# A change to a kernel

A Trainium2 kernel in Tile. Each change is traced through the code before it is run; then its result is given, and at the end why.

## The inputs

From the reference program:

~~~python
D_MODEL = 1024
BATCH = 1
SEQ = 1024
DEPTH = 1
DEC_BATCH = 8
DEC_SEQ = 1
PAST_LEN = 1024
PAGE_SIZE = 128
HEAD_DIM = 64
NSA_HEADS = 8
NSA_KV_HEADS = 2
NSA_REP = NSA_HEADS // NSA_KV_HEADS
CMP_LEN = 32
CMP_STRIDE = 16
SEL_LEN = 64
SEL_TOPK = 16
WINDOW = 512
Q_BLOCK = 128
ROPE_THETA = 10000.0
GDN_HEADS = 4
GDN_DK = 128
GDN_DV = 128
CONV_W = 4
GDN_CHUNK = 64
NSA_Q_W = NSA_HEADS * HEAD_DIM
NSA_KV_W = NSA_KV_HEADS * HEAD_DIM
GDN_QK_W = GDN_HEADS * GDN_DK
GDN_V_W = GDN_HEADS * GDN_DV
GDN_CONV_CH = 2 * GDN_QK_W + GDN_V_W
MIX_W = NSA_Q_W + GDN_V_W
IN_W = NSA_Q_W + 6 * NSA_KV_W + 3 * NSA_HEADS + GDN_CONV_CH + GDN_V_W + 2 * GDN_HEADS
_FF_RAW = -(-8 * D_MODEL // 3)
D_FF = -(-_FF_RAW // 256) * 256
NEG = -1e30
SEL_BONUS = 1e4
EPS = 1e-6
kernel_name = 'hybrid_nsa_gdn_decode_step'
F32 = jnp.float32
_drawn_inputs = setup_inputs
def setup_inputs(seed: int = 0) -> dict:
    key = jax.random.key(seed)
    ks = jax.random.split(key, 20)
    n_pages = PAST_LEN // PAGE_SIZE
    n_pool = DEC_BATCH * n_pages * 5 // 4
    w_buf = min(WINDOW, PAST_LEN)
    G, dh = NSA_KV_HEADS, HEAD_DIM
    nrm = jax.random.normal
    page_table = jax.random.permutation(ks[0], n_pool)[:DEC_BATCH * n_pages].reshape(DEC_BATCH, n_pages).astype(jnp.int32)
    return {
        'x_prompt': nrm(ks[1], (BATCH, SEQ, D_MODEL), F32),
        'x_sample': nrm(ks[2], (DEC_BATCH, DEC_SEQ, D_MODEL), F32),
        'cache_nsa_kv': nrm(ks[3], (DEPTH, n_pool, PAGE_SIZE, 4, G, dh), F32),
        'cache_nsa_win': nrm(ks[4], (DEPTH, DEC_BATCH, w_buf, 2, G, dh), F32),
        'state_gdn_S': 0.1 * nrm(ks[5], (DEPTH, DEC_BATCH, GDN_HEADS, GDN_DK, GDN_DV), F32),
        'state_gdn_conv': nrm(ks[6], (DEPTH, DEC_BATCH, CONV_W - 1, GDN_CONV_CH), F32),
        'page_table': page_table,
        'norm_mix': 1.0 + 0.02 * nrm(ks[7], (DEPTH, D_MODEL), F32),
        'w_in': nrm(ks[8], (DEPTH, D_MODEL, IN_W), F32) * D_MODEL ** -0.5,
        'nsa_cmp_pe': 0.1 * nrm(ks[9], (DEPTH, 2, CMP_LEN, dh), F32),
        'nsa_cmp_w': nrm(ks[10], (DEPTH, 2, CMP_LEN, dh, dh), F32) * (CMP_LEN * dh) ** -0.5,
        'gdn_conv_w': 0.5 * nrm(ks[11], (DEPTH, CONV_W, GDN_CONV_CH), F32),
        'gdn_a_log': jnp.log(jax.random.uniform(ks[12], (DEPTH, GDN_HEADS), F32, 1.0, 16.0)),
        'gdn_dt_bias': jnp.log(jnp.expm1(jax.random.uniform(ks[13], (DEPTH, GDN_HEADS), F32, 0.001, 0.1))),
        'gdn_norm': 1.0 + 0.02 * nrm(ks[14], (DEPTH, GDN_DV), F32),
        'w_out': nrm(ks[15], (DEPTH, MIX_W, D_MODEL), F32) * MIX_W ** -0.5,
        'norm_ffn': 1.0 + 0.02 * nrm(ks[16], (DEPTH, D_MODEL), F32),
        'w_gate_up': nrm(ks[17], (DEPTH, D_MODEL, 2 * D_FF), F32) * D_MODEL ** -0.5,
        'w_down': nrm(ks[18], (DEPTH, D_FF, D_MODEL), F32) * D_FF ** -0.5,
        'norm_final': 1.0 + 0.02 * nrm(ks[19], (D_MODEL,), F32),
    }
def setup_inputs(seed=0):
    import zlib
    import numpy as np
    out = dict(_drawn_inputs(seed))
    spreads = {}
    factors = {'gdn_norm': 6.652, 'norm_ffn': 4.133, 'norm_final': 2.824}
    for name, (base, spread) in spreads.items():
        noise = np.random.default_rng([zlib.crc32(name.encode()), seed]).standard_normal(out[name].shape)
        drawn = base * np.exp(spread * noise) if base else spread * noise
        out[name] = __import__('jax').numpy.asarray(drawn.astype(out[name].dtype))
    for name, factor in factors.items():
        out[name] = (out[name] * factor).astype(out[name].dtype)
    return out
~~~

## The kernel

This version passes the check below. Parts that the changes do not touch are left out, as marked.

~~~python
from contextlib import ExitStack
from itertools import chain
import numpy as np
import concourse.bass as bass
import concourse.tile as tile
from concourse import mybir
from concourse._compat import with_exitstack
F32 = mybir.dt.float32
F32R = mybir.dt.float32r
BF = mybir.dt.bfloat16
I32 = mybir.dt.int32
AF = mybir.ActivationFunctionType
OP = mybir.AluOpType
AX = mybir.AxisListType
D = 1024
T = 1024
NB = 8
NT = T + NB
CH = 344
FF = 2816
EPS = 1e-6
NEG = -1e30
PSUM = bass.MemoryType.PSUM
DRAM = bass.MemoryType.DRAM
ID, ONE, UIN, GSM, C2S, SEL, IDX, GE = 0, 128, 256, 384, 512, 528, 544, 560
BM, SB, MD, MW, MC, CW = 561, 565, 568, 696, 824, 1336
def _constants():
    i = np.arange(128)
    c = np.zeros((128, CW), np.float32)
    c[:, ID:ID + 128] = np.eye(128)
    c[:, ONE:ONE + 128] = 1.0
    c[:, UIN:UIN + 128] = i[:, None] <= i[None, :]
    c[:, GSM:GSM + 128] = (i[:, None] // 4) == (i[None, :] // 4)
    n, s = np.arange(63)[:, None] * 16, np.arange(16)[None, :] * 64
    c[:63, C2S:C2S + 16] = (n < s + 64) & (n + 32 > s)
    for g in range(2):
        c[:, SEL + 8 * g:SEL + 8 * g + 8] = (i[:, None] // 32 + 4 * g) == np.arange(8)[None, :]
    c[:, IDX:IDX + 14] = np.arange(1, 15)[None, :]
    c[:, GE] = i >= 31
    r = np.arange(48)
    c[64:112, BM:BM + 4] = (r[:, None] % 16) // 4 == np.arange(4)[None, :]
    c[64:112, SB:SB + 3] = r[:, None] // 16 == np.arange(3)[None, :]
    c[:, MD:MD + 128] = np.where(i[None, :] > i[:, None], NEG, 0.0)
    c[:, MW:MW + 128] = np.where(i[None, :] < i[:, None], NEG, 0.0)
    for b in range(8):
        end = np.arange(64)[None, :] * 16 + 31
        c[:, MC + 64 * b:MC + 64 * b + 64] = np.where(end > 128 * b + i[:, None], NEG, 0.0)
    inv = (10000.0 ** (-np.arange(32) * 2.0 / 64)).astype(np.float32)
    pos = np.minimum(np.arange(NT), T).astype(np.float32)
    ang = (pos[:, None] * inv[None, :]).astype(np.float64)
    co, si = np.cos(ang).astype(np.float32), np.sin(ang).astype(np.float32)
    rope = np.concatenate([co, co, si, -si], axis=1)
    return c, rope
def _ap(a, off, pat):
    return bass.AP(tensor=a.tensor, offset=a.offset + off, ap=[list(p) for p in pat])
class InOrder:
    def __init__(self, tc, engine):
        self.tc, self.engine = tc, engine
    def __getattr__(self, name):
        op = getattr(self.engine, name)
        def issue(*args, **kw):
            i = op(*args, **kw)
            self.tc.keep_in_program_order(i)
            return i
        return issue
# ... lines 66 to 72 stand in the diff
    xp = A['x_prompt'][0]
    xs = A['x_sample'].rearrange("b t d -> (b t) d")
    w_in = A['w_in'][0]
    kv_p = kv_p.rearrange("l b s k g d -> (l b s) (k g d)")
    win_p = win_p.rearrange("l b s k g d -> (l b s) (k g d)")
    kv_s = kv_s.rearrange("l b s k g d -> (l b s) (k g d)")
    win_s = win_s.rearrange("l b s k g d -> (l b) s (k g d)")
    win_c = A['cache_nsa_win'].rearrange("l b s k g d -> (l b) s (k g d)")
    def pool(name, bufs=1, side="left", space=None):
        kw = {"space": space} if space is not None else {"side": side}
        return tc.tile_pool(name=name, bufs=bufs, reuse_waits="tile", **kw)
    dram = ctx.enter_context(tc.tile_pool(name="dram", bufs=1, space=DRAM))
    con = ctx.enter_context(pool("con"))
    q_scr = dram.tile([T, 512], F32, name="q_scr")
    w_scr = dram.tile([512, 256], F32, name="w_scr")
    c_scr = dram.tile([12, 128, T], F32, name="c_scr")
    z_scr = dram.tile([4, 128, T], F32, name="z_scr")
    u_scr = dram.tile([128, 32, 128], F32, name="u_scr")
    k_scr = dram.tile([8, 128, 2560], F32, name="k_scr")
    x_scr = dram.tile([2, 128, 32, 32], F32, name="x_scr")
    x2_scr = dram.tile([8, 128, 4, 128], F32, name="x2_scr")
    h_scr = dram.tile([8, 128, NT], F32, name="h_scr")
    g_scr = dram.tile([22, 128, NT], F32, name="g_scr")
    m_scr = dram.tile([D, NT], F32, name="m_scr")
    psg_stack = ctx.enter_context(ExitStack())
    psg = psg_stack.enter_context(tc.tile_pool(name="psg", bufs=2, space=PSUM))
    ps_now, ps_bufs = [None], {}
    ALIAS = {"mm": "X", "tp": "S", "gd": "g"}
    def bank(tag="mm"):
        tag = ALIAS.get(tag, tag) if tag not in ps_bufs else tag
        if tag == "g":
            return psg.tile([128, 512], F32, name="g", bufs=2)
        return ps_now[0].tile([128, 512], F32, name=tag, bufs=ps_bufs[tag])
    def psum_phase(p, **bufs):
        ps_now[0] = p
        ps_bufs.clear()
        ps_bufs.update(bufs)
    def schedule(*streams):
        clock = 0.0
        live = [[0.0, None, g] for g in streams]
        while live:
            free = [x for x in live if x[1] is None or x[1]()]
            ready = [x for x in free if x[0] <= clock]
            x = ready[0] if ready else min(free, key=lambda x: x[0])
            clock, x[1] = max(clock, x[0]), None
            step = next(x[2], live)
            if step is live:
                live.remove(x)
            elif callable(step):
                x[1] = step
            else:
                clock += step[0]
                x[0] = clock + step[1]
    def split(h, l, src):
        S.copy(h, src)
        V.tensor_tensor(l, src, h.bitcast(F32), op=OP.subtract)
    class Stores(list):
        def __init__(self, dma=None):
            self.dma = dma or send
        def flush(self):
            while self:
                self.dma(*self.pop(0))
        def put(self, dst, src):
            self.append((dst, src))
    def bc(col, n):
        return col.to_broadcast([col.shape[0], n])
    K = con.tile([128, MD], F32, name="K")
    ident, ones, uinc = K[:, ID:ID + 128], K[:, ONE:ONE + 128], K[:, UIN:UIN + 128]
# ... lines 141 to 152 left out
    be = mp.tile([128, 9, 4], F32, name="be")
# ... lines 154 to 157 left out
    G.dma_start(a_b, _ap(A['gdn_a_log'], 0, [[0, 128], [1, 4]]))
    G.dma_start(d_b, _ap(A['gdn_dt_bias'], 0, [[0, 128], [1, 4]]))
    G.dma_start(nw, _ap(A['gdn_norm'], 0, [[1, 128], [1, 1]]))
# ... lines 161 to 190 left out
    def conv_channels(start, pc, xh, xl):
# ... lines 192 to 194 left out
        for q in range(3):
            st = pc.tile([28, 512], F32, name="lt")
            c4 = slice(512 * q, 512 * q + 512)
            ld(st[:24], A['state_gdn_conv'].rearrange("l b j c -> (l b j) c")[:, c4])
            ld(st[24:28], A['gdn_conv_w'].rearrange("l j c -> (l j) c")[:, c4])
            for m in range(4):
                tr(pv[:, 4 * q + m], st[:, 128 * m:128 * m + 128], ident[:28, :28])
# ... lines 202 to 228 left out
        for q in range(3):
            p = bank("tp")
            for m in range(4):
                tr(p[:11, 128 * m:128 * m + 128], last[:, 4 * q + m], ident)
# ... lines 233 to 236 left out
        ld(conv_s[0, :, 0:2], A['state_gdn_conv'][0, :, 1:3])
# ... lines 238 to 245 left out
        G.tensor_tensor(wl, raw, wh.bitcast(F32), op=OP.subtract)
# ... lines 247 to 254 left out
    def in_proj(left):
# ... lines 256 to 261 left out
        def load(px, ts):
            out = []
            for t in ts:
# ... lines 265 to 267 left out
                out.append((n, c0, x))
# ... lines 269 to 289 left out
        def raw_weights(cols, ks):
            out = []
            for k in ks:
# ... lines 293 to 297 left out
                out.append(raw)
            return out
        def weights(pw, cols, ncol, loaded=None):
            wh, wl = [], []
            for k in range(8):
# ... lines 303 to 308 left out
                wh.append(h)
                wl.append(l)
# ... lines 311 to 395 left out
        raws.append(first.enter_context(pool("nr", 2, "right")))
        pw = first.enter_context(pool("nw", 2, "right"))
        with pool("px", 2) as px:
            c_rope = A['c_rope'][:T].rearrange("(t p) c -> p t c", p=128)
            xt = load(px, (0,))
            ld(K[:, :128], A['c_f32'][:, :128])
            g8 = px.tile([8, 128], F32, name="g8", bufs=1)
            ld(g8, A['norm_mix'].rearrange("l (k p) -> (l k) p", p=128))
# ... lines 404 to 406 left out
            tr(p[:, :8], g8, ident[:8, :8])
# ... lines 408 to 413 left out
            ld(K[:, 128:], A['c_f32'][:, 128:MD])
            xt += load(px, (4, 5))
            ld(rope[:, 2:8], c_rope[:, 2:8])
            ld(rope[:NB, 8], A['c_rope'][T:])
            xt += load(px, (6, 7, 8))
            tmp = px.tile([128, 768], F32, name="masktmp", bufs=1)
            ld(tmp, A['c_f32'][:, MD:])
# ... lines 421 to 431 left out
        def rest(start):
            raws.append(left.enter_context(pool("nr", 2, "right")))
# ... lines 434 to 471 left out
        V.tensor_scalar(be, be, 1.0, None, op0=OP.add)
# ... lines 473 to 488 left out
    def sumsq(gw, pv, tag):
# ... lines 490 to 492 left out
        V.tensor_reduce(out=ss, in_=sq, op=OP.add, axis=AX.X)
        V.tensor_scalar(ss, ss, EPS, None, op0=OP.add)
        return rsqrt(gw, ss, [128, 4], tag)
    def prepare_first(gw, c):
# ... lines 497 to 500 left out
        p = four(lambda o, h: tr(o.bitcast(F32R), k_[:, h], identr), "g")
# ... lines 502 to 512 left out
        G.affine_select(out=dc, in_=dc, compare_op=OP.is_ge, fill=0.0, base=0,
                        pattern=[[0, 4], [1, 128]], channel_multiplier=-1)
        yield 0.9, 0.5
        return pk, kn
    def prepare_second(gw, out, c, pk, kn):
        ke, kg, kT, dc, eg = (pk[:, n] for n in range(5))
        p = four(lambda o, h: tr(o, kn[:, h], ident), "g")
# ... lines 520 to 548 left out
    def double_blocks(gw):
        zeroed, out = [], Stores(nc.sync.dma_start)
        for n in range(2):
            X = [gw.tile([128, 8, 128], F32, name=f"X{a}{n}", bufs=1) for a in ("a", "t")]
            Us = [gw.tile([128, 8, 128], F32, name=f"U{a}{n}", bufs=1) for a in range(2)]
            zeroed.append(X + Us)
# ... lines 555 to 607 left out
    def gdn_scan(start):
        yield lambda: "z" in start
        with pool("gs", 2) as gw:
# ... lines 611 to 614 left out
            for c in range(8):
                S0, S1 = Sst[c % 2], Sst[(c + 1) % 2]
                kg, qg, aq, zt, WT, u = pre
# ... lines 618 to 640 left out
                late = yield from scan_output(gw, out, c, qg, aq, vn, S0, zt)
# ... lines 642 to 645 left out
    def scan_prelude(gw, c):
# ... lines 647 to 653 left out
        ke, kg, kT, aq, qg = (pk[:, n] for n in range(5))
# ... lines 655 to 658 left out
        p = four(lambda o, h: tr(o.bitcast(F32R), v_[:, h], identr), "tp")
# ... lines 660 to 662 left out
        p = four(lambda o, h: tr(o.bitcast(F32R), q_[:, h], identr), "tp")
# ... lines 664 to 668 left out
        if c:
            WT = gw.tile(HB, F32, name="WT", bufs=1)
# ... lines 671 to 673 left out
        else:
            WT = None
# ... lines 676 to 680 left out
        V.tensor_tensor(aq, p, aq, op=OP.mult)
        G.tensor_tensor(qg, q_, qg, op=OP.mult)
        yield 0.9, 0.0
        return kg, qg, aq, zt, WT, u
    def scan_output(gw, out, c, qg, aq, vn, S0, zt):
        def outp(o, h):
            if c:
                mm(o, lhsT=qg[:, h], rhs=S0[:, h], start=True, stop=False)
            mm(o, lhsT=aq[:, h], rhs=vn[:, h], start=not c, stop=True)
# ... lines 690 to 694 left out
        V.tensor_reduce(out=os_, in_=sq, op=OP.add, axis=AX.X)
# ... lines 696 to 702 left out
        def late():
            S.activation(zt, zt, AF.Silu)
            p = four(lambda oo, h: tr(oo, o[:, h], ident), "tp")
# ... lines 706 to 708 left out
    def compress_setup(pool):
        cw = pool.tile([128, 2, 8, 2, 64], F32, name="cmp_w")
        for src in range(2):
            for hf in range(2):
                ld(cw[:, src, :, hf], _ap(A['nsa_cmp_w'], src * 32 * 4096 + hf * 16 * 4096,
                                          [[64, 128], [2 * 4096, 8], [1, 64]]))
        pe = pool.tile([32, 128], F32, name="cmp_pe")
        ld(pe, _ap(A['nsa_cmp_pe'], 0, [[128, 32], [1, 128]]))
        p = bank("g")
        tr(p[:, :32], pe, ident[:32, :32])
# ... lines 719 to 727 left out
        S.copy(sh[0:64], p[64:128, 1:4:2])
        S.copy(sh[64:128], p[0:64, 0:4:2])
        V.tensor_tensor(cst[0:64], p[0:64, 0:4:2], sh[0:64], op=OP.add)
        V.tensor_tensor(cst[64:128], p[64:128, 1:4:2], sh[64:128], op=OP.add)
        return cw, cst
    def compress(pool, cw, cst, kt2, s0, ns):
        cvt = pool.tile([128, ns, 64], F32, name="cvt")
        V.memset(cvt[:, :, 63], 0.0)
        for src in range(2):
            for g in range(2):
                p = bank("g")
                pv = p[:, :64 * ns].rearrange("p (s n) -> p s n", n=64)
                for i in range(8):
                    mm(pv, lhsT=cw[:, src, i].rearrange("p h e -> p (h e)"), rhs=kt2[:, 2 * src + g, :, i, :],
                       start=i == 0, stop=i == 7)
                sh = pool.tile([128, ns, 64], F32, name="csh")
                a, b = slice(64 * g, 64 * g + 64), slice(64 - 64 * g, 128 - 64 * g)
                dst = cvt if src else sv['ckt'][:, s0:s0 + ns]
                S.copy(sh[a], pv[b])
                if g == 0:
                    V.scalar_tensor_tensor(dst[a, :, 0:63], pv[a, :, 0:63], cst[a, src:src + 1], sh[a, :, 1:64],
                                           op0=OP.add, op1=OP.add)
                else:
                    V.scalar_tensor_tensor(dst[a, :, 0:63], pv[a, :, 1:64], cst[a, src:src + 1], sh[a, :, 0:63],
                                           op0=OP.add, op1=OP.add)
                yield 1.7, 0.0
        p = bank("g")
        for s in range(ns):
            tr(p[:64, 128 * s:128 * s + 128], cvt[:, s], ident)
        S.copy(sv['cvn'][:, s0:s0 + ns], p[:64, :128 * ns].rearrange("p (s e) -> p s e", s=ns))
    def pairs_to_columns(pool, kt2, s, j, g_rows):
        p = bank("g")
        for x in range(4):
            o = p[:, 128 * x:128 * x + 128]
            if g_rows.dtype == F32R:
                tr(o.bitcast(F32R), g_rows[:, x], identr)
            else:
                tr(o, g_rows[:, x], ident)
        S.copy(kt2[:, :, s, :, 16 * j:16 * j + 16], p.rearrange("p (x n i) -> p x i n", x=4, i=8))
    def compress_prompt(pool, cw, cst):
        kt2 = pool.tile([128, 4, 1, 8, 64], F32, name="kt2p")
        for j in range(4):
            raw = pool.tile([128, 2, 4, 64], F32, name="cpr")
            ld(raw.rearrange("p l x d -> p l (x d)"),
               kv_p[256 * j:256 * j + 256, 0:256].rearrange("(p l) c -> p l c", l=2))
            cp = pool.tile([128, 4, 2, 64], F32, name="cpc")
            (S.copy if j % 2 else V.tensor_copy)(cp.rearrange("p x l d -> p l x d"), raw)
            pairs_to_columns(pool, kt2, 0, j, cp.rearrange("p x l d -> p x (l d)"))
            yield 0.85, 0.3
        yield from compress(pool, cw, cst, kt2, 0, 1)
    def mixers(tail):
        with pool("mid") as mid, pool("psb", space=PSUM) as ps:
            psum_phase(ps, S=3, X=2, O=1)
            rest = front()
            ckt_, cvn_, gsc_ = (mid.tile(sh, F32, name=n) for sh, n in
                                (([128, 9, 64], "ckt"), ([64, 9, 128], "cvn"), ([128, 8, 24], "gsc")))
            V.memset(ckt_[:, :, 63], 0.0)
            sv.update(ckt=ckt_, cvn=cvn_, gsc=gsc_)
            cw, cst = compress_setup(mid)
            def attention_main():
                yield lambda: "gdn" in start and "nat2" in start
                with pool("at", 2) as at:
                    with pool("ac", 1) as tmp:
                        yield from compress_prompt(tmp, cw, cst)
                    with pool("as", 1) as tmp:
                        for g in range(2):
                            start["stack", g] = yield from attention_stacks(at, tmp, g)
                    yield lambda: "nat" in start
# ... lines 796 to 806 stand in the diff
        with pool("lg", 1, "left") as lg:
            neg = lg.tile([128, 8, 24], F32, name="neg")
            V.tensor_scalar(neg, gab[:, :8, :24], -1.0, None, op0=OP.mult)
            V.tensor_copy(sv['gsc'].rearrange("p i (g b h) -> p i g h b", g=2, b=3),
                          softplus(lg, neg, [128, 8, 24]).rearrange("p i (g h b) -> p i g h b", g=2, b=3))
        yield from gdn_prepare(start)
        yield from gdn_scan(start)
        start.update(gdn=1)
        yield lambda: "free" in start and done["C"] >= 1
        yield from sample_gdn()
        yield from sample_attention(cw, cst)
        hT = start["hT"] = residual_tiles(tail.enter_context(pool("ht", 1, "right")))
        rn = start["rn"] = tail.enter_context(pool("rn", 1, "right")).tile([128, 9], F32, name="rn")
        with pool("rs", 1, "right") as op:
            yield from residual(op, hT)
        op = start["op"] = tail.enter_context(ExitStack())
        op = start["oq"] = start["op"].enter_context(pool("oq", 1, "right"))
        for c in range(2):
            last = max(u for u, (i, g) in enumerate(UNITS) if i < 3 * c + 3)
            yield from out_proj(op, hT, c, lambda: done["W"] > last)
            for _ in norm_stats(op, hT, rn, c):
                pass
        start["last"] = ([out_weights(op, m) for m in range(2)], out_mix(op, 2, (4, 5, 6, 7)),
                         [out_raw(op, m) for m in (2, 3)])
# ... lines 831 to 837 stand in the diff
            done["Q"] += 1
            yield 0.3, 0.0
    def attention_maxima(start, done):
        for u, (i, g) in enumerate(UNITS):
            yield lambda: "aw" in start and done["Q"] > u and done["F"] >= u - 1
            start["n", u] = yield from score_maxima(start["aw"], start["stack", g], start[u], g, i)
            done["A"] += 1
    def attention_offsets(start, done):
        for u, (i, g) in enumerate(UNITS):
            yield lambda: done["A"] > u
            yield from offset_rows(start["aw"], *start["n", u], start[u][1], g, i)
            done["F"] += 1
    def attention_values(start, done):
        for u, (i, g) in enumerate(UNITS):
            yield lambda: done["F"] > u and done["P"] >= u - 0
            start["o", u] = yield from values_unit(start["aw"], start["stack", g], start[u], g, i)
            done["C"] += 1
    def attention_post(start, done):
        for u, (i, g) in enumerate(UNITS):
            yield lambda: done["C"] > u
            store = write_unit(start["aw"], start["o", u], g, i)
            done["P"] += 1
            yield 0.0, 2.0
            store()
            done["W"] += 1
        done["P"] += 1
    sv = {}
    def attention_stacks(at, aw, g):
        st = {}
        gs = slice(64 * g, 64 * g + 64)
        for br, nm in ((1, "s"), (2, "w")):
            kn = aw.tile([128, 8, 64], F32, name="kn_a", bufs=2)
            vn = at.tile([128, 8, 64], F32, name=f"v{nm}")
            kl = at.tile([128, 1024], F32R, name=f"k{nm}l")
            for x, o in ((kn, (256 if br == 1 else 0) + 64 * g), (vn, (384 if br == 1 else 128) + 64 * g)):
                for k, sc in ((0, kv_p[:512] if br == 1 else w_scr), (4, kv_p[512:] if br == 1 else win_p)):
                    ld(x[:, k:k + 4], sc[:, o:o + 64].rearrange("(t p) d -> p t d", p=128))
            G.memset(kl[64:128].bitcast(F32), 0.0)
            (S.copy if g else V.tensor_copy)(kl[64:112], bc(K[64:112, SB + br:SB + br + 1], 1024))
            h2 = aw.tile([128, 8, 2, 64], F32R, name="kh2")
            l2 = aw.tile([128, 8, 64], F32R, name="kl2")
            S.copy(h2, kn[:, :, None].to_broadcast([128, 8, 2, 64]))
            V.tensor_tensor(l2, kn, h2[:, :, 0].bitcast(F32), op=OP.subtract)
            kh = at.tile([128, 1024], F32R, name=f"k{nm}h")
            yield 0.0, 1.0
            for x, n, dst in ((h2.rearrange("p t a d -> p t (a d)"), 128, kh), (l2, 64, kl)):
                for t4 in range(2):
                    p = bank("S").bitcast(F32R)
                    for t in range(4):
                        tr(p[:n, 128 * t:128 * t + 128], x[:, 4 * t4 + t], identr)
                    (S.copy if t4 else V.tensor_copy)(dst[:n, 512 * t4:512 * t4 + 512], p[:n].bitcast(F32))
                    yield 0.43, 0.2
            st.update({nm + "v": vn, nm + "h": kh, nm + "l": kl})
        kh = at.tile([128, 64], F32R, name="kch")
        kl = at.tile([128, 64], F32R, name="kcl")
        G.memset(kl[64:128].bitcast(F32), 0.0)
        ck = sv['ckt'][gs, 0]
        S.copy(kh[0:64], ck)
        S.copy(kh[64:128], ck)
        V.tensor_tensor(kl[0:64], ck, kh[gs].bitcast(F32), op=OP.subtract)
        V.tensor_copy(kl[64:112], bc(K[64:112, SB:SB + 1], 64))
        st.update(ch=kh, cl=kl, cv=sv['cvn'][:, 0:1, gs])
        return st
    def load_queries(aw, g, i):
        t0 = slice(128 * i, 128 * i + 128)
        qn = aw.tile([128, 4, 64], F32, name="qn")
        ld(qn, q_scr[t0, 256 * g:256 * g + 256].rearrange("p (h d) -> p h d", d=64))
        q2 = aw.tile([128, 4, 2, 64], F32R, name="q2")
        S.mul(q2[:, :, 0], qn, 0.125)
        V.scalar_tensor_tensor(q2[:, :, 1], qn, 0.125, q2[:, :, 0].bitcast(F32), op0=OP.mult, op1=OP.subtract)
        qt = aw.tile([128, 512], F32R, name="qt_a", bufs=3)
        qo = aw.tile([128, 512], F32R, name="qo", bufs=3)
        G.memset(qo[64:128].bitcast(F32), 0.0)
        def finish():
            p = bank("S").bitcast(F32R)
            for h in range(4):
                tr(p[:, 128 * h:128 * h + 128], q2[:, h].rearrange("p a d -> p (a d)"), identr)
# ... lines 915 to 921 left out
    def score_maxima(aw, st, q, g, i):
        nk, w0, nw_ = window(i)
        md, mw, mc = maskb[:, 0:128], maskb[:, 128:256], maskb[:, 256 + 64 * i:320 + 64 * i]
        qt, qo = q
        nb, sm = (aw.tile([128, 2, 3, 4], F32, name=n) for n in ("nb", "sm"))
        for x, v in ((nb, 3e38), (sm, 0.0)):
            G.memset(x[:, 1] if nk <= 512 else x[:, 1, 0], v)
        for br, nm, n, k0 in ((0, "c", 64, 0), (1, "s", nk, 0), (2, "w", nw_, w0)):
            full = n - n % 512
            pieces = [(a, 512) for a in range(0, full, 512)] + ([(full, n - full)] if n > full else [])
            for y, (a, w) in enumerate(pieces):
                per = min(4, 512 // w)
                for h0 in range(0, 4, per):
                    p = bank("S")
                    pv = p[:, :per * w].rearrange("p (h k) -> p h k", h=per)
                    for h in range(per):
                        hs = slice(128 * (h0 + h), 128 * (h0 + h) + 128)
                        masks = []
                        if br == 0:
                            masks.append((pv[:, h], mc))
                        if br == 2 and a == 0 and i >= 4:
                            masks.append((pv[:, h, 0:128], mw))
                        if br and a + w == n:
                            masks.append((pv[:, h, w - 128:w], md))
# ... lines 946 to 950 left out
                    V.tensor_reduce(out=nb[:, y, br, h0:h0 + per], in_=pv, op=OP.max, axis=AX.X, negate=True)
# ... lines 952 to 956 left out
    def offset_rows(aw, nb, sm, qo, g, i):
        yield 0.0, 1.5
        sh = [128, 12]
        nb, sms = (x.rearrange("p y b h -> p y (b h)") for x in (nb, sm))
        off = aw.tile([128, 112], F32R, name="off")
        G.memset(off[:, 0:64].bitcast(F32), 0.0)
        ov = off[:, 64:112].rearrange("p (x l) -> p x l", l=4)
        b, sm = nb[:, 0], sms[:, 0]
# ... lines 965 to 982 left out
        V.tensor_tensor(sm, sm, pw.bitcast(F32), op=OP.mult)
        s1, t1, z2, r1 = (aw.tile(sh, F32, name=n) for n in ("s1", "t1", "z2", "r1"))
        V.tensor_scalar(s1, sm, 1.0, None, op0=OP.add)
# ... lines 986 to 1005 left out
        tr(p[:112, 0:128], off, identr)
# ... lines 1007 to 1010 left out
    def values_unit(aw, st, q, g, i):
        nk, w0, nw_ = window(i)
        md, mw, mc = maskb[:, 0:128], maskb[:, 128:256], maskb[:, 256 + 64 * i:320 + 64 * i]
        qt, qo = q
# ... lines 1015 to 1021 left out
        def weighted(due):
            for n, pf, v, w in reversed(due):
                x = mm(O[64 * (n % 2):64 * (n % 2) + 64], lhsT=v, rhs=pf[:w], start=n < 2, stop=n > last - 2)
                if n != due[-1][0]:
                    tc.keep_in_program_order(x)
        late = []
        for n, (br, nm, a, w, mask) in enumerate(blocks):
# ... lines 1029 to 1038 left out
            late.append((n, pf, st[nm + "v"][:w, a // 128], w))
# ... lines 1040 to 1057 left out
    def sample_gdn_body(gw):
# ... lines 1059 to 1091 left out
        for b in range(NB):
            s0 = gw.tile([128, 4, 128], F32, name="sg_S", bufs=8)
            ld(s0, A['state_gdn_S'][0, b].rearrange("h k v -> k h v"))
            st.append(s0)
# ... lines 1096 to 1103 left out
        for h in range(4):
            tr(pv[:, h], sr[:, 128 * h:128 * h + 128], ident[:16, :16])
# ... lines 1106 to 1112 left out
        V.tensor_tensor(qk, qk, vn, op=OP.mult)
        V.tensor_tensor(o, o, qk, op=OP.add)
        yield 0.0, 1.0
        out = Stores(nc.sync.dma_start)
        for b in range(NB):
            p = bank("g")
            pb = p.rearrange("p (h v) -> p h v", h=4)
            for h in range(4):
                mm(pb[:, h], lhsT=bc(vn[:, h, b:b + 1], 128), rhs=ident, start=True, stop=True)
            t = gw.tile([128, 4, 128], F32, name="sg_t", bufs=2)
            G.tensor_tensor(st[b], st[b], eg[:, :, b, None].to_broadcast([128, 4, 128]), op=OP.mult)
            V.tensor_tensor(t, pb, k_[:, :, b, None].to_broadcast([128, 4, 128]), op=OP.mult)
            V.tensor_tensor(t, t, st[b], op=OP.add)
            out.flush()
            out.put(S_s[0, b].rearrange("h k v -> k h v"), t)
            yield 0.9, 0.3
        out.flush()
        sq = gw.tile([128, 32], F32, name="sg_sq2", bufs=1)
        of = o.rearrange("p h b -> p (h b)")
        V.tensor_tensor(sq, of, of, op=OP.mult)
        p = bank("g")
        mm(p[:, 0:32], lhsT=ones, rhs=sq, start=True, stop=True)
        ss = gw.tile([128, 32], F32, name="sg_ss2", bufs=1)
        V.tensor_scalar(ss, p[:, 0:32], 1.0 / 128, EPS, op0=OP.mult, op1=OP.add)
        ro = rsqrt(gw, ss, [128, 32], "so")
        V.tensor_tensor(of, of, ro, op=OP.mult)
        S.activation(zs, zs, AF.Silu)
        V.scalar_tensor_tensor(o, o, nw, zs, op0=OP.mult, op1=OP.mult)
        G.dma_start(m_scr[512:1024, T:].rearrange("(h p) b -> p h b", p=128), o)
    def sample_attention(cw, cst):
        with pool("sa", 1, "right") as sa, pool("sw", 2, "right") as sw:
            yield from sample_attention_body(cw, cst, sa, sw)
    def sample_attention_body(cw, cst, sa, sw):
        pt = sa.tile([128, 64], I32, name="pt")
        ld(pt, _ap(A['page_table'], 0, [[0, 128], [1, 64]]))
        io = sa.tile([128, 1], I32, name="io")
        G.iota(io, pattern=[[0, 1]], base=0, channel_multiplier=1)
        iof = sa.tile([128, 1], F32, name="iof")
        V.tensor_copy(iof, io)
        V.tensor_scalar(iof[64:128], iof[64:128], -64.0, None, op0=OP.add)
        ix = sa.tile([128, 32], I32, name="ix")
        for hf in range(2):
            r = slice(64 * hf, 64 * hf + 64)
            V.tensor_scalar(ix[r], pt[r].rearrange("p (j t) -> p j t", t=2)[:, :, hf], 64.0, iof[r],
                            op0=OP.mult, op1=OP.add)
        pool_rows = A['cache_nsa_kv'].rearrange("l n (p t) k g d -> (l n p) (t k g d)", t=2)
        qb = sa.tile([128, NB, 32], F32, name="qb")
        V.memset(qb, 0.0)
        p = bank("g")
        for t in range(4):
            tr(p[:, 8 * t:8 * t + 8], samp[:, 128 * t:128 * t + 128], ident[:8, :8])
        for x, o in ((4, 768), (5, 1024)):
            tr(p[:, 8 * x:8 * x + 8], samp[:, o:o + 128], ident[:8, :8])
        for h in range(8):
            g, r = divmod(h, 2)
            a, b = slice(64 * (h // 4), 64 * (h // 4) + 64), slice(64 * r, 64 * r + 64)
            S.mul(qb[a, :, h], p[b, 8 * g:8 * g + 8], 0.125)
        kn = sa.tile([128, 2, NB], F32, name="knew")
        S.copy(kn, p[:, 32:48].rearrange("p (a b) -> p a b", a=2))
        gt = sa.tile([8, 24], F32, name="sgate")
        S.activation(gt, gab[:8, 8, :24], AF.Exp, scale=-1.0)
        V.tensor_scalar(gt, gt, 1.0, None, op0=OP.add)
        V.reciprocal(gt, gt)
        g_scr = dram.tile([8, 24], F32, name="g_scr")
        G.dma_start(g_scr, gt)
        gr = sa.tile([128, 2, 3], F32, name="gr")
        V.memset(gr, 0.0)
        for b in range(NB):
# ... lines 1181 to 1186 stand in the diff
            vs, kss, kws = [], [], []
            rows = [slice(32 * x, 32 * x + 32) for x in range(4)]
            for b in range(4 * grp, 4 * grp + 4):
                s = b % 2
                if s == 0:
                    kt2 = sw.tile([128, 4096], F32, name="kt2", bufs=1).rearrange(
                        "p (x s i n) -> p x s i n", x=4, s=2, i=8)
                vb = sw.tile([128, 4, 2, 128], F32, name="vb", bufs=4)
                ks = sw.tile([128, 1024], F32, name="ks", bufs=4)
                wk = sw.tile([128, 4, 128], F32, name="wk", bufs=1)
# ... lines 1197 to 1211 stand in the diff
                    for l in range(2):
                        o = 256 * (j % 2) + 128 * l
                        tr(pk[:, o:o + 128].bitcast(F32R), kx[:, l], identr)
                    if j % 2:
                        V.tensor_copy(ks[:, 256 * j - 256:256 * j + 256].rearrange("p (j q l) -> p j l q", j=2, l=2),
                                      pk.rearrange("p (j l q) -> p j l q", j=2, l=2))
                    yield 0.12, 0.5
                    pairs_to_columns(sw, kt2, s, j, cp.rearrange("p x l d -> p x (l d)"))
                    yield 0.25, 0.3
                p = bank("g")
                for j in range(4):
                    tr(p[:, 128 * j:128 * j + 128], wk[:, j], ident)
                kw = sw.tile([128, 512], F32, name="kw", bufs=4)
                V.tensor_copy(kw, p)
                yield 0.85, 0.0
                for l, x in ((vs, vb), (kss, ks), (kws, kw)):
                    l.append(x)
                if s:
                    yield from compress(sw, cw, cst, kt2, b, 2)
            late = sw.tile([128, 4096], F32, name="kt2", bufs=1)
            wvs = [late[:, 1664 + 512 * x:2176 + 512 * x].rearrange("p (j d) -> p j d", j=4) for x in range(4)]
            for x in range(4):
                ld(wvs[x], win_c[4 * grp + x, :, 128:256].rearrange("(p j) c -> p j c", j=4))
            def queries(out, n, rhs):
                for x in range(4):
                    mm(out[rows[x], 0:n], lhsT=qb[:, 4 * grp + x], rhs=rhs(x), start=True, stop=True)
            for o, src in ((0, lambda x: kss[x][:, 0:512]), (512, lambda x: kss[x][:, 512:1024]),
                           (1025, lambda x: kws[x])):
                p = bank("g")
                queries(p, 512, src)
                S.copy(Sc[:, o:o + 512], p)
                yield 1.0, 0.2
            p = bank("g")
            for a in range(2):
                queries(p[:, a:], 1, lambda x: kn[:, a, 4 * grp + x:4 * grp + x + 1])
            queries(p[:, 2:], 63, lambda x: sv['ckt'][:, 1 + 4 * grp + x, 0:63])
            S.copy(Sc[:, 1024:1538:513], p[:, 0:2])
            S.copy(Sc[:, 1538:1601], p[:, 2:65])
            yield 0.5, 3.0
            nb = sw.tile([128, 3], F32, name="snb")
            sm = sw.tile([128, 3], F32, name="ssm")
            def soft(k, a, b):
                V.tensor_reduce(out=nb[:, k:k + 1], in_=Sc[:, a:b], op=OP.max, axis=AX.X, negate=True)
                S.activation(Sc[:, a:b], Sc[:, a:b], AF.Exp, bias=nb[:, k:k + 1], accum_out=sm[:, k:k + 1])
                V.reciprocal(sm[:, k:k + 1], sm[:, k:k + 1])
            soft(0, 1538, 1601)
            V.tensor_scalar(Sc[:, 1538:1601], Sc[:, 1538:1601], sm[:, 0:1], None, op0=OP.mult)
            p = bank("g")
            tr(p[:64, 0:128], Sc[:, 1538:1602], ident)
            pct = sw.tile([64, 128], F32, name="pct", bufs=1)
            S.copy(pct, p[:64, 0:128])
            yield 0.2, 0.8
            p = bank("g")
            mm(p[:, 0:16], lhsT=pct[:63], rhs=K[:63, C2S:C2S + 16], start=True, stop=True)
            t1 = sw.tile([128, 16], F32, name="t1")
            S.copy(t1, p[:, 0:16])
            yield 0.2, 0.6
            p = bank("g")
            mm(p[:, 0:16], lhsT=K[:, GSM:GSM + 128], rhs=t1, start=True, stop=True)
            idx = K[:, IDX:IDX + 14]
            mn = sw.tile([128, 2], F32, name="mn")
            eq = sw.tile([128, 14], F32, name="eq")
            V.tensor_reduce(out=mn[:, 0:1], in_=p[:, 1:15], op=OP.min, axis=AX.X)
            V.scalar_tensor_tensor(eq, p[:, 1:15], mn[:, 0:1], idx, op0=OP.is_equal, op1=OP.mult)
            V.tensor_reduce(out=mn[:, 1:2], in_=eq, op=OP.max, axis=AX.X)
            V.tensor_scalar(eq, idx, mn[:, 1:2], NEG, op0=OP.is_equal, op1=OP.mult)
            sb = Sc[:, 64:960].rearrange("p (n t) -> p n t", t=64)
            V.tensor_tensor(sb, sb, eq[:, :, None].to_broadcast([128, 14, 64]), op=OP.add)
# ... lines 1280 to 1285 left out
            for q in range(4):
                p = bank("g")
                if q < 2:
                    for x in range(4):
                        j, l = divmod(4 * q + x, 2)
                        tr(p[:, 128 * x:128 * x + 128], Sc[:, 256 * j + l:256 * j + 256:2], ident)
                elif q == 2:
                    for x in range(4):
                        tr(p[:, 128 * x:128 * x + 128], Sc[:, 1025 + 128 * x:1153 + 128 * x], ident)
                else:
                    tr(p[:64, 0:128], Sc[:, 1538:1602], ident)
# ... lines 1297 to 1301 left out
            pn = sw.tile([128, 2, 8], F32, name="pn")
# ... lines 1303 to 1306 left out
            for a in range(2):
                tr(p[:8, 128 * a:128 * a + 128], pn[:, a], ident)
            pnt = sw.tile([8, 256], F32, name="pnt", bufs=1)
# ... lines 1310 to 1326 left out
            os_ = sw.tile([128, 128], F32, name="osum", bufs=1)
# ... lines 1328 to 1332 left out
            tr(p[:, 0:128], os_, ident)
# ... lines 1334 to 1347 left out
        at.tiles, at.pool = H, hp
        return at
    def residual(op, hT):
        for t in range(9):
# ... lines 1352 to 1356 left out
            for k4 in range(2):
                p = bank("g")
                pv = p.rearrange("p (k t) -> p k t", k=4)
                for k in range(4):
                    kk = 4 * k4 + k
                    tr(pv[:, k, :n].bitcast(F32R), x[:n, 128 * kk:128 * kk + 128], identr[:n, :n])
                S.copy(hT.tiles[k4][:, :, c0:c0 + n], pv[:, :, :n])
                yield 0.25, 0.5
    def out_raw(op, m, gw=None, slot=None):
        raw = gw.tile([128, 8, 128], F32, name=f"q{slot}") if slot else op.tile([128, 8, 128], F32, name="woraw", bufs=2)
        ld(raw, A['w_out'][0, :, 128 * m:128 * m + 128].rearrange("(k p) c -> p k c", p=128))
# ... lines 1368 to 1376 left out
        (eng or G).tensor_tensor(wl, raw, wh.bitcast(F32), op=OP.subtract)
# ... lines 1378 to 1383 left out
    def out_mix(op, c, ks):
        n = CUTS[c][1]
        out = []
        for k in ks:
# ... lines 1388 to 1391 left out
            out.append((k, h, l))
        return out
    def out_proj(op, hT, c, ready):
# ... lines 1395 to 1401 left out
        for m in range(8):
            wh, wl = w.pop(0)
# ... lines 1404 to 1412 left out
            if m < 6:
                w.append(out_weights(op, m + 2))
# ... lines 1415 to 1423 left out
    def norm_stats(op, hT, r, c):
# ... lines 1425 to 1430 left out
        for m in range(1, 9):
            if m < 8:
                sq.append(op.tile([128, 384], F32, name="mraw", bufs=2))
# ... lines 1434 to 1448 left out
    def norm_ffn(op, hT, r, B, gff, c):
# ... lines 1450 to 1455 left out
        for m in range(9):
            late, low = low, []
            if m < 8:
                h = hT(m, slice(a0, a0 + n0))
                V.scalar_tensor_tensor(h, h, gff[:, m:m + 1], p[:, :n0], op0=OP.mult, op1=OP.mult)
                for nh in range(2):
                    a, b = max(a0, HN * nh), min(a0 + n0, HN * nh + HN)
                    if a < b:
                        hi, lo = (t[:, m % 4, a - HN * nh:b - HN * nh] for t in B[m // 4, nh])
                        S.copy(hi, hT(m, slice(a, b)))
                        low.append((lo, hT(m, slice(a, b)), hi.bitcast(F32)))
# ... lines 1467 to 1496 left out
    W_GU = A['w_gate_up'][0]
# ... lines 1498 to 1502 left out
    def gu_raw(gw, k2, cols, slot=None):
# ... lines 1504 to 1512 left out
    def pair_tiles(gw, ht, u, slots=range(7)):
# ... lines 1514 to 1518 left out
    def plain_weights(gw, j, dst, slots, eng=None):
# ... lines 1520 to 1539 left out
    def pair_raw(gw, u):
        o = FF * (u % 2) + 128 * (1 + 2 * (u // 2))
        r = []
        for k2 in range(2):
            raw, i = gu_raw(gw, k2, (o,))
            r.append(raw)
# ... lines 1546 to 1559 left out
    def parts(plan, step, dst, src, eng, lag=2):
        plan.setdefault(step, []).append(lambda: S.copy(dst()[0], src))
        plan.setdefault(step + lag, []).append(
            lambda: eng.tensor_tensor(dst()[1], src, dst()[0].bitcast(F32), op=OP.subtract))
    def pair_weights(w, a11, a12, a21, a22, G=G):
# ... lines 1565 to 1569 left out
        def add(step, eng, out, x, y, op):
            plan.setdefault(step, []).append(lambda: eng.tensor_tensor(out, x, y, op=op))
# ... lines 1572 to 1611 left out
    def gate_pair(gw, B, w, prep):
        out = []
        for q, n, p in pair_products(B, w, 4, prep, SERIAL):
            if n == 0:
                si = ring(gw, "si", 10, [128, 4, 258])
                out.append(si)
# ... lines 1618 to 1670 left out
    def group_build(pools, r, g, C, spare=None):
# ... lines 1672 to 1676 left out
        def part(step, b, src):
            def hi():
                c = combo(pools, b, g % 2, [128, 2, 2, HN])
                C[b] = c[:, 0], c[:, 1]
                for k in range(2):
                    S.copy(c[:, 0, k], src[k])
            def lo():
                for k in range(2):
                    V.tensor_tensor(C[b][1][:, k], src[k], C[b][0][:, k].bitcast(F32), op=OP.subtract)
            plan.setdefault(step, []).append(hi)
            plan.setdefault(step + (1 if spare is not None else 3), []).append(lo)
        def sub(step, o, a, b, eng=G if spare is not None else V):
# ... lines 1689 to 1691 left out
            plan.setdefault(step, []).append(f)
# ... lines 1693 to 1722 left out
    def down_raw(gw, v):
        raw = gw.tile([128, 4, 256], F32, name=f"q{9 - v % 2}")
        g, m = v // 4, v % 4
        ld(raw, A['w_down'][0, 128 + 512 * g:640 + 512 * g, 256 * m:256 * m + 256].rearrange("(k p) c -> p k c", p=128))
# ... lines 1727 to 1731 left out
    def straight_pair(C, w, acc, m, prep):
        for x in range(2):
            for h in range(2):
                p = ps_now[0].tile([128, 2, 512], F32, name="Z", bufs=4)[:, :, :258]
                for q in range(2):
                    for k2 in range(2):
                        bh, bl = C[k2, h]
# ... lines 1739 to 1746 left out
    def down_pair(C, w, acc, m, prep, first):
        banks = {}
        for n, (tag, b) in enumerate(ORDER):
# ... lines 1750 to 1753 left out
            bh, bl = C[b]
# ... lines 1755 to 1769 left out
    def last_weights(gw, pools):
        gs, wd = [], []
        gf = combo(pools, "T1", 1, [128, D], F32)
        ld(gf, _ap(A['norm_final'], 0, [[0, 128], [1, D]]))
        for x, j in enumerate((0, 21)):
            for dst, b, src in ((gs, ((0, 0), "T3")[x], g_scr[j]),
                                (wd, ("T2", (1, 0))[x], A['w_down'][0, 128 * j:128 * j + 128])):
# ... lines 1777 to 1782 left out
                dst.append((t[:, 0], t[:, 1]))
# ... lines 1784 to 1816 left out
    with tail, pool("hn") as hp, pool("gw") as gw:
        gff = gw.tile([128, 8], F32, name="gff")
        ld(gff, _ap(A['norm_ffn'], 0, [[1, 128], [128, 8]]))
        B = {(k, n): [hp.tile([128, 4, HN], F32R, name=f"b{k}{n}{x}") for x in "hl"] for k in range(2) for n in range(2)}
        with pool("psc", space=PSUM) as ps:
# ... lines 1822 to 1825 left out
            wraw.append(out_raw(op, 4, gw, 12))
# ... lines 1827 to 1836 left out
            for m in range(NE):
                if m > 1:
                    wo.append(out_weights(op, m, wraw[m - 2], gw, ((4, 5), (6, 9), (10, 11))[m - 2], (V, G)[m % 2]))
                banks.append(bank("g" if m % 3 == 2 else "mm")[:, :n2])
                out_part(banks[m], wo[m], mix, range(4), n2)
            def mixes(ks):
                for k in ks:
# ... lines 1844 to 1846 left out
                    mix.append((k, h, l))
# ... lines 1848 to 1857 left out
            for m in range(8):
                if m >= NE:
                    banks.append(bank("g" if m % 3 == 2 else "mm")[:, :n2])
# ... lines 1861 to 1865 left out
                if m < 2:
                    wo.append(out_weights(op, m + 5, eng=(V, G)[m]))
                elif m == 2:
                    wo.append(out_weights(op, 7, None, gw, (4, 5), G))
# ... lines 1870 to 1880 left out
            def last_norm():
# ... lines 1882 to 1888 left out
                pools.append(tail.enter_context(pool("tw", 1, "right")))
                todo.append(token_sums(hT, B, hp, pools[1]))
# ... lines 1891 to 1910 left out
            def ahead():
# ... lines 1912 to 1914 left out
            plain_piece(gw, B, w1, s1, 3, ahead)
# ... lines 1916 to 1918 left out
        with pool("psd", space=PSUM) as ps:
# ... lines 1920 to 1929 left out
            C = [{} for _ in range(5)]
            for u in range(20):
# ... lines 1932 to 1936 left out
                else:
# ... lines 1938 to 1941 left out
                    prep = both(pair_weights(w_next, *a[0]), group_build(pools, gr, 0, C[0], spare))
# ... lines 1943 to 1950 left out
        with pool("psf", space=PSUM) as ps:
# ... lines 1952 to 1955 left out
            for v in range(20):
# ... lines 1957 to 1963 left out
                if i == 0:
# ... lines 1965 to 1969 left out
                    if g < 4:
                        build = group_build(pools, group_raw(gw, g + 1), g + 1, C[g + 1])
                    else:
                        build = last_weights(gw, pools)
                def steps():
                    for n in range(14):
                        next(wp, None)
                        if i or n > 11:
                            last.append(next(build, None))
                        yield
                if straight(g):
                    straight_pair(C[g], w, acc, 2 * i, steps())
                else:
                    down_pair(C[g], w, acc, 2 * i, steps(), g == 0)
# ... lines 1984 to 1999 left out
def kernel(**inputs):
# ... lines 2001 to 2003 left out
    arrays, args = {}, {}
# ... lines 2005 to 2007 left out
    for name, a in data.items():
        arrays[f"in_{name}_dram"] = a
        args[name] = nc.dram_tensor(f"in_{name}_dram", a.shape, mybir.dt.from_np(a.dtype), kind="ExternalInput").ap()
    outs = [nc.dram_tensor(f"out_{i}_dram", s, F32, kind="ExternalOutput").ap() for i, s in enumerate(_OUTS)]
    with tile.TileContext(nc) as tc:
        hybrid_step(tc, args, outs)
    r = _run(nc, [arrays], core_ids=[0])
    return tuple(r.results[0][f"out_{i}_dram"] for i in range(len(_OUTS)))
~~~

## The check

Each version is built for the chip and then run in the instruction-level simulator with its race detector on. The run must end, and the outputs must be finite and agree with the reference within bounds. A version can fail by a data race, a semaphore race, a deadlock, NaN or inf, wrong values, a read of memory that it has not written, or a refusal by the build. The simulator fills memory that was never written with NaN and refuses most reads of bytes that still belong to an earlier tile. Tile gives a tile its slot at its first write; tiles of one tag take their slots in the order in which the code first writes them, while other ready work may be reordered; a deadlock over slots is found when the kernel is built.

## Change 1, to the kernel above

~~~diff
--- before.py
+++ after.py
@@ -66,7 +66,17 @@
 @with_exitstack
 def hybrid_step(ctx, tc, A, O):
     nc = tc.nc
-    mm, tr = nc.tensor.matmul, nc.tensor.transpose
+    pinned = [False]
+    def mm(*args, **kw):
+        i = nc.tensor.matmul(*args, **kw)
+        if pinned[0]:
+            tc.keep_in_program_order(i)
+        return i
+    def tr(*args, **kw):
+        i = nc.tensor.transpose(*args, **kw)
+        if pinned[0]:
+            tc.keep_in_program_order(i)
+        return i
     V, S, G = nc.vector, nc.scalar, nc.gpsimd
     ld, send = nc.sync.dma_start, nc.sync.dma_start
     y_p, y_s, kv_p, win_p, S_p, conv_p, kv_s, win_s, S_s, conv_s = O
@@ -796,11 +806,13 @@
                     start.update(free=1)
                     with pool("aq", 2) as aq, pool("aw", 2) as aw:
                         start.update(aq=aq, aw=aw)
+                        pinned[0] = True
                         yield lambda: done["P"] == 17
             start, done = {}, dict(Q=0, A=0, F=0, C=0, P=0, W=0)
             schedule(rest(start), attention_main(), small_streams(cw, cst, start, done, tail), attention_post(start, done),
                      attention_queries(start, done), attention_offsets(start, done), attention_maxima(start, done),
                      attention_values(start, done))
+            pinned[0] = False
         return start["hT"], start["rn"], start["oq"], start["op"], start["last"]
     def small_streams(cw, cst, start, done, tail):
         yield lambda: "k" in start
@@ -831,7 +843,7 @@
     UNITS = [(i, g) for i in (2,1,0,5,4,3,7,6) for g in range(2)]
     def attention_queries(start, done):
         for u, (i, g) in enumerate(UNITS):
-            yield lambda: "aq" in start and done["A"] >= u - 1 and done["C"] >= u - 3
+            yield lambda: "aq" in start and done["A"] >= u - 1 and done["C"] >= u - 2
             q = load_queries(start["aq"], g, i)
             yield 0.3, 1.0
             start[u] = q()
@@ -1181,6 +1193,19 @@
             ld(gr[32 * (b % 4):32 * (b % 4) + 8, b // 4], g_scr[b].rearrange("(h k) -> h k", k=3))
         oS = sa.tile([128, 4, NB], F32, name="oS")
         NS, NW, NC = 1024, 1537, 1601
+        ahead = []
+        def gather(jj):
+            x = sw.tile([128, 2, 4, 128], F32, name="gx", bufs=4)
+            G.indirect_dma_start(out=x.rearrange("p a b c -> p (a b c)"), out_offset=None, in_=pool_rows,
+                                 in_offset=bass.IndirectOffsetOnAxis(ap=ix[:, jj:jj + 1], axis=0))
+            cp = sw.tile([128, 4, 2, 64], F32R, name="cpx", bufs=4)
+            kx = sw.tile([128, 2, 128], F32R, name="kx", bufs=4)
+            for l in range(2):
+                ld(cp[:, :, l].bitcast(F32), x[:, l, 0:2].rearrange("p a (g d) -> p (a g) d", d=64))
+            ld(kx.bitcast(F32), x[:, :, 2])
+            ahead.append((x, cp, kx))
+        for jj in range(2):
+            gather(jj)
         for grp in range(2):
             Sc = sw.tile([128, 1664], F32, name="Sc", bufs=1)
             V.memset(Sc[:, NC:1602], 0.0)
@@ -1197,15 +1222,9 @@
                 w_rows = win_c[b].rearrange("(p j) c -> p j c", j=4)
                 ld(wk, w_rows[:, :, 0:128])
                 for j in range(4):
-                    x = sw.tile([128, 2, 4, 128], F32, name="gx", bufs=2)
-                    jj = 4 * b + j
-                    G.indirect_dma_start(out=x.rearrange("p a b c -> p (a b c)"), out_offset=None, in_=pool_rows,
-                                         in_offset=bass.IndirectOffsetOnAxis(ap=ix[:, jj:jj + 1], axis=0))
-                    cp = sw.tile([128, 4, 2, 64], F32R, name="cpx")
-                    kx = sw.tile([128, 2, 128], F32R, name="kx")
-                    for l in range(2):
-                        ld(cp[:, :, l].bitcast(F32), x[:, l, 0:2].rearrange("p a (g d) -> p (a g) d", d=64))
-                    ld(kx.bitcast(F32), x[:, :, 2])
+                    if 4 * b + j + 2 < 32:
+                        gather(4 * b + j + 2)
+                    x, cp, kx = ahead.pop(0)
                     V.tensor_copy(vb[:, j], x[:, :, 3])
                     if j % 2 == 0:
                         pk = bank("g")
~~~

### Trace

1. The diff, hunk by hunk.
 - `mm` and `tr` become wrappers that call `tc.keep_in_program_order(i)` on the TensorE instruction while `pinned[0]` is true.
 - `attention_main` sets `pinned[0] = True` once pools `aq` and `aw` are open. `mixers` clears it after `schedule`.
 - `attention_queries` waits for `done["C"] >= u - 2` instead of `u - 3` (tags `qn`, `q2`, `qt_a`, `qo`).
 - `gather(jj)` and the list `ahead` are new. Tags `gx`, `cpx`, `kx` get `bufs=4`, and two gathers are issued before the `grp` loop.
 - The loop over `j` calls `gather(4 * b + j + 2)` under a guard and pops the oldest triple.

2. Wrapper values. Both wrappers return `i`, and `weighted` uses the result of `mm` as `x`. Operands and keywords pass through unchanged, so start and stop flags stay as written. Flag accumulation in PSUM is unaffected by keeping the instructions in program order.

3. Double marking. In `weighted`, `tc.keep_in_program_order(x)` is called on a matmul that the wrapper may already have marked. Whether a second mark on one instruction is harmless depends on the builder, and no printed line shows it. Nothing printed makes it a fault, so this stays as residual risk.

4. What pinning can break. A pinned PE instruction cannot be overtaken by a later pinned one. The danger is a PE instruction waiting for a slot whose last reader, or that reader's producer, is emitted later. Data dependencies point backwards in program order, so only slot waits can point forwards. Each tag that crosses streams must be tried.

5. `qt_a` and `qo`, `bufs=3`. Could the transposes of unit u wait for a values matmul not yet emitted? Unit 3 takes the slots of unit 0, whose last reader is `values_unit` 0. The old guard at u = 3 was `C >= 0`, which let the transpose be emitted before those readers. The new guard is `C >= 1`, so unit 0 is fully emitted. At u = 8, `C >= 6` means units 0 to 5 are emitted, and the slot is that of unit 5. At u = 15, `C >= 13` covers unit 12. The changed guard closes the cycle that pinning would otherwise make.

6. Does the tighter guard stall the Python schedule? Q(u) needs C through unit u-3 and A through u-2. A(u) needs Q(u) and F through u-2. F(u) needs A(u). C(u) needs F(u) and P through u-1. P(u) needs C(u). Every requirement ends in a smaller unit or an earlier stage. At u = 0 the thresholds are -1, -2, -1 and 0, all met. At the end P reaches 16, then the extra increment gives 17, which meets `done["P"] == 17`. No stream is stranded.

7. `nb` and `sm`, pool `aw` with two slots. Maxima(u) waits for `F >= u - 1`, so the offsets through unit u-2 are emitted. The third unit, u = 2, needs `F >= 1` and reuses the slots of unit 0. Closed.

8. `O` has one PSUM slot. Values(u) waits for `P >= u`, and `write_unit` for u-1 runs before that increment. Its reads of `O` come from that call, as far as `start["o", u]` shows; the body is left out. `q2` and `qn` have two slots, and `finish` of u-2 ran inside the same generator before unit u. Both close on generator order.

9. `S` has three banks. In `score_maxima` the tile's reduce follows its matmuls, and `finish` does not show a yield holding its tile. The values and offsets bodies are partly left out. Each stream appears to hold at most one `S` tile at a time, so three streams fit three banks, but this is not fully printed.

10. `g` has two banks. In the sample loop, `pk` is opened at even `j`, kept through a yield, and filled at odd `j`. `pairs_to_columns` takes the second bank between, and its `S.copy` releases it. Does another stream take `g` then? `compress_prompt` uses `g`, but it ends before `start.update(free=1)`, and the sample code waits for `"free"`. The attention code shown uses `S` and `O`. At `j == 3` the second `pk` is evacuated before `p = bank("g")` for `wk`. No forward wait.

11. The sample stores under pinning. `sg_t` has two buffers; at b = 2 the slot of b = 0 is needed, and `out.flush()` at b = 1 already emitted its store. The reader precedes the writer.

12. Gather indices. The prologue issues 0 and 1. At b = 0, j = 0 it gathers 2 and pops 0. At b = 3, j = 3 (jj = 15) it gathers 17 and pops 15, crossing into group 1 while the list persists outside `grp`. At b = 7, j = 1 (jj = 29) it gathers 31 and pops 29. For jj = 30 and 31 the guard is false, and 30 then 31 are popped. Each page entry matches its consumer, and `ix[:, jj:jj + 1]` stays in 32 columns. `ix` is written in both halves before the prologue.

13. Slots of the gather tags. At the peak, jj, jj+1 and jj+2 are live: three of four. Gather 4, emitted at jj = 2, takes the slot of 0. Its `vb` copy, `kx` transposes and `cp` transposes were all emitted at jj = 0. No tile needs a reader emitted later.

14. Ordering of the new DMAs. The `ld` calls read `x` from SBUF after the indirect DMA. The Trainium skill's DMA page says issue order does not order two DMAs and that a completion semaphore must be awaited; here `x` is one tracked tile, so the read-after-write is recorded and given a wait. All 1024 columns of `x` are filled by the gather; `cp` is filled for l = 0 and 1, and `kx` whole. No unwritten bytes are read, and the F32R bitcast writes are those used before.

15. `kt2`, `bufs=1`. `late` reuses the slot of the last pair tile after `compress` is emitted. The group 1 gathers issued early touch only `gx`, `cpx`, `kx`, so they do not wait for `late`. Closed.

16. Space. `gx` grows by two times 4 KiB, `cpx` by two times 2 KiB, `kx` by two times 1 KiB: 14 KiB per partition. This pool is on the right while `mid`, `at`, `aq` and `aw` stand on the left. Several of their tiles are left out, so the total cannot be formed. The growth is real and is the main possible refusal.

17. Forecast. No race, wrong index or unwritten read follows from the printed lines. The riskiest new access is the pinned transpose into the `qt_a` path for unit u, and `done["C"] >= u - 2` closes it. Left over are a slot cycle in unprinted bodies under pinning and the 14 KiB of growth. A pass is the likelier result.

Verdict before the run: it passes the check (chance of passing: 73 in 100).

### Result

The version passed the check.

## Why change 1 passed

A near version deadlocked:

~~~text
DeadlockException: Deadlock detected!
Tile qo_6365 (needed by I-6366, InstMemset from kernel.py::922) is waiting for a slot of tag 'qo' (without tag= or offset=, a tile's tag is its name) of pool 'aq' (bufs=3); all of that tag's slots are held by qo_5961, qo_6046, qo_6167.
Tile qt_a_6364 (needed by I-6414, InstTensorCopy from kernel.py::927) is waiting for a slot of tag 'qt_a' (without tag= or offset=, a tile's tag is its name) of pool 'aq' (bufs=3); all of that tag's slots are held by qt_a_5960, qt_a_6045, qt_a_6166.
[cut]
~~~

From that version to this one:

~~~diff
--- before.py
+++ after.py
@@ -844,5 +844,5 @@
     def attention_queries(start, done):
         for u, (i, g) in enumerate(UNITS):
-            yield lambda: "aq" in start and done["A"] >= u - 1 and done["C"] >= u - 3
+            yield lambda: "aq" in start and done["A"] >= u - 1 and done["C"] >= u - 2
             q = load_queries(start["aq"], g, i)
             yield 0.3, 1.0
~~~

The place most easily broken is the three-slot ring of `qt_a` and `qo`. Unit u takes the slots of unit u-3, whose last readers include the PE work of `values_unit` u-3. With `pinned[0]` set, `mm` and `tr` hold TensorE instructions in program order. A later unit's PE work that needs the new tile must therefore not be written before that last read.

`done["C"] >= u - 2` ensures this: C counts finished `values_unit` calls, so units 0 to u-3 are already written. At u = 3 it asks for C = 1, at u = 15 for C = 13.

The near version differs only by `u - 3`. At u = 3 that admits C = 0. Its build stopped with `qo_6365`, needed by a memset, and `qt_a_6364`, needed by a tensor copy, each waiting while three tiles held all slots of its tag. The printed message names the waiting tiles and holders, not the PE instructions. Likely, pinned PE work that needs the new tile stood ahead of the values matmuls that would free the oldest one.

In the passing kernel before the change, `u - 3` was safe because nothing pinned most of the PE work, so ready values matmuls could be moved ahead. The rule, from the task's statement of Tile, is that slots are given at first write and other ready work may be reordered; pinning removes that freedom.

On a chip. No chip run of this version is shown, and a pass in the simulator leaves that open.

The trace in hindsight. Step 5 decided it: it set the guard against `bufs=3` and found that the old guard admits the new unit before the readers of the old slot. The near version's message confirms both tags. Its wording leaves out one link: `finish` transposes into an `S` bank, and by the message it is the tensor copy, and for `qo` the memset, that waits for the slot.

Step 9 rested on left-out lines: "three streams" is not a printed count, since queries, maxima, offsets and values are four streams with PE work, and the bank of the transpose target in `offset_rows` is hidden. Step 8 guessed the use of `O` in `write_unit`. The pass settles the doubts of step 3 (a second mark on one instruction), step 9 (banks) and step 16 (14 KiB more: 8 + 4 + 2) for this build only.

To carry over. When a change pins an engine's instructions in program order, check for each ring of slots shared between streams that the guard on taking a slot counts the emitted last reader of the tile `bufs` units back.
